# A change to a kernel

A Trainium2 kernel in raw Bass. Each change is traced through the code before it is run; then its result is given, and at the end why.

## The inputs

From the reference program:

~~~python
D_MODEL = 1024
BATCH = 1
SEQ = 512
DEPTH = 1
PLE_DIM = 256
HEAD_DIM = 64
MOBA_HEADS = 8
MOBA_BLOCK = 256
MOBA_TOPK = 3
MOBA_Q_CHUNK = 16
DIFF_HEADS = 4
DIFF_V_DIM = 2 * HEAD_DIM
ROPE_THETA = 500000.0
ROPE_DIM = HEAD_DIM // 4
DENSE_Q_BLOCK = 128
EPS = 1e-6
MOBA_W = MOBA_HEADS * HEAD_DIM
DIFF_QK_W = DIFF_HEADS * 2 * HEAD_DIM
DIFF_W = DIFF_HEADS * DIFF_V_DIM
MIX_W = MOBA_W + DIFF_W
SPLIT_SIZES = (MOBA_W, MOBA_W, MOBA_W, DIFF_QK_W, DIFF_QK_W, DIFF_W, MIX_W)
PROJ_W = sum(SPLIT_SIZES)
kernel_name = "hybrid_moba_diffattn_gated_ple"
_drawn_inputs = setup_inputs
def setup_inputs(seed: int = 0) -> dict:
    key = jax.random.key(seed)
    ks = jax.random.split(key, 14)
    f32 = jnp.float32
    nrm = lambda k, shape, s: jax.random.normal(k, shape, f32) * s
    return {
        "x": nrm(ks[0], (BATCH, SEQ, D_MODEL), 1.0),
        "p": nrm(ks[1], (DEPTH, BATCH, SEQ, PLE_DIM), 1.0),
        "w_in": nrm(ks[2], (DEPTH, D_MODEL, PROJ_W), D_MODEL ** -0.5),
        "w_out": nrm(ks[3], (DEPTH, MIX_W, D_MODEL), MIX_W ** -0.5),
        "g_mix": 1.0 + nrm(ks[4], (DEPTH, D_MODEL), 0.02),
        "diff_lq1": nrm(ks[5], (DEPTH, HEAD_DIM), 0.1),
        "diff_lk1": nrm(ks[6], (DEPTH, HEAD_DIM), 0.1),
        "diff_lq2": nrm(ks[7], (DEPTH, HEAD_DIM), 0.1),
        "diff_lk2": nrm(ks[8], (DEPTH, HEAD_DIM), 0.1),
        "g_subln": 1.0 + nrm(ks[9], (DEPTH, DIFF_V_DIM), 0.02),
        "w_ple": nrm(ks[10], (DEPTH, PLE_DIM, D_MODEL), PLE_DIM ** -0.5),
        "w_ple_gate": nrm(ks[11], (DEPTH, D_MODEL, D_MODEL), D_MODEL ** -0.5),
        "g_ple": 1.0 + nrm(ks[12], (DEPTH, D_MODEL), 0.02),
        "g_final": 1.0 + nrm(ks[13], (D_MODEL,), 0.02),
    }
def setup_inputs(seed=0):
    import zlib
    import numpy as np
    out = dict(_drawn_inputs(seed))
    spreads = {}
    factors = {'g_mix': 4.607,
     'diff_lq1': 200.0,
     'diff_lq2': 3.226,
     'diff_lk2': 4.96,
     'g_subln': 24.585,
     'g_ple': 200.0,
     'g_final': 20.62,
     'p': 3.633,
     'w_ple': 3.626,
     'w_ple_gate': 5.163}
    for name, (base, spread) in spreads.items():
        noise = np.random.default_rng([zlib.crc32(name.encode()), seed]).standard_normal(out[name].shape)
        drawn = base * np.exp(spread * noise) if base else spread * noise
        out[name] = __import__('jax').numpy.asarray(drawn.astype(out[name].dtype))
    for name, factor in factors.items():
        out[name] = (out[name] * factor).astype(out[name].dtype)
    return out
~~~

## The kernel

This version passes the check below. Parts that the changes do not touch are left out, as marked.

~~~python
import numpy as np
import concourse.bass as bass
from concourse import mybir
from concourse.alu_op_type import AluOpType as ALU
from contextlib import ExitStack
D_MODEL, SEQ, PLE_DIM, HEAD_DIM = 1024, 512, 256, 64
MOBA_HEADS, MOBA_BLOCK, MOBA_TOPK, DIFF_HEADS = 8, 256, 3, 4
ROPE_THETA, ROPE_DIM = 500000.0, 16
EPS = 1e-6
LAMBDA_INIT = 0.8 - 0.6 * 1.0
P = 128
assert min(MOBA_TOPK, SEQ // MOBA_BLOCK) == SEQ // MOBA_BLOCK
def build_program(nc, x_t, x, p_t, w_in, w_out, w_gate, w_ple, g_mix, g_ple, g_subln, g_final, lams,
# ... lines 14 to 17 left out
    KT = D_MODEL // P
    ST = SEQ // P
    NU = D_MODEL // P
    MOBA_UNITS = MOBA_HEADS * HEAD_DIM // P
    NH = D_MODEL // SEQ
    HALF = HEAD_DIM
    Q, K, Z, V = range(4)
# ... lines 25 to 29 left out
    SCALE = float(HEAD_DIM) ** -0.5
    T_IN = 0
    T_PLE = T_IN + 4 * NU
    T_P = T_PLE + 2
    T_OUT = T_P + 1
    T_GATE = T_OUT + NH * KT // 2
    T_ALL = T_GATE + NH * KT // 2
    RAW = 4
    ctx = ExitStack()
    with ctx:
        def sb(name, shape, dt=f32):
            return ctx.enter_context(nc.sbuf_tensor(name, shape, dt))
        def sem(name):
            return ctx.enter_context(nc.semaphore(name))
        wsplit = sb("wsplit", [P, 4, 2, 1024], f32r)
# ... lines 45 to 54 stand in the diff
                  wsplit[:, :, :, :].rearrange("p a s c -> p (a s c)")]
        wgate_n = [csplit[:, 0:8192], wsplit[:, :, :, :].rearrange("p a s c -> p (a s c)")]
# ... lines 57 to 63 left out
        raw = sb("raw", [P, RAW, 1024])
        hbuf = sb("hbuf", [P, 4096])
        tbuf = sb("tbuf", [P, 4096])
        xt_raw = hbuf[:, :].rearrange("p (k c) -> p k c", k=KT)
        probs = hbuf[:, 0:2560].rearrange("p (m c) -> p m c", m=2)
        zbuf = hbuf[:, 2560:4096].rearrange("p (b c) -> p b c", b=3)
        h = hbuf[:, :].rearrange("p (s d) -> p s d", s=ST)
        shuf = tbuf[:, 0:1024].rearrange("p (b c) -> p b c", b=2)
        rot = tbuf[:, 1024:2048].rearrange("p (b c) -> p b c", b=2)
        rope_r = tbuf[:, 2048:3072].rearrange("p (b c) -> p b c", b=2)
        rstd = tbuf[:, 3072:3584]
        ztanh = tbuf[:, 3584:4096]
        pe = tbuf[:, :].rearrange("p (s d) -> p s d", s=ST)
# ... lines 77 to 83 stand in the diff
        gm = sb("gm", [P, KT])
        gp = sb("gp", [P, KT])
        gs = sb("gs", [P, 1])
        gs8 = sb("gs8", [P, 1])
        lam_in = sb("lam_in", [P, 4, HEAD_DIM])
        lam_pr = sb("lam_pr", [P, 2, HEAD_DIM])
# ... lines 90 to 96 stand in the diff
        rinv = sb("rinv", [P, ST, 2])
        ssq = sb("ssq", [P, ST, 2])
        ssa = sb("ssa", [P, ST])
        hrs = sb("hrs", [P, ST])
        fsq = sb("fsq", [P, ST, 2])
        fsa = sb("fsa", [P, ST])
        frs = sb("frs", [P, ST])
        def ps(name):
            return ctx.enter_context(nc.psum_tensor(name, [P, 2, SEQ], f32))
        pj, sc, tr, ou = ps("pj"), ps("sc"), ps("tr"), ps("ou")
# ... lines 107 to 137 stand in the diff
            for first, to, stride, n in pt_blocks(step):
                src = tr[:, :, first * P:(first + n) * P].rearrange("p m (b c) -> p m b c", b=n)
                dst = store.rearrange("p m (b c) -> p m b c", c=P)[:, :, to:to + stride * (n - 1) + 1:stride, :]
# ... lines 141 to 152 left out
            return ITEMS.index((kind, n, t))
        block = ctx.enter_context(nc.Block())
# ... lines 155 to 163 stand in the diff
                    src = w_ple[(j - T_PLE) * P:(j - T_PLE + 1) * P, :]
                elif j < T_OUT:
                    dst, src = halves, p_t.rearrange("(k p) c -> p k c", k=2)
                else:
                    w, t = (w_out, j - T_OUT) if j < T_GATE else (w_gate, j - T_GATE)
                    n, c = divmod(t, KT // 2)
# ... lines 170 to 177 stand in the diff
            for j in range(T_GATE, T_ALL):
                load_tile(j)
            for t in range(ST):
                sp.wait_ge(f_out, t + 1)
                sp.dma_start(out[t * P:(t + 1) * P, :], h[:, t, :]).then_inc(stored, 16)
            sp.wait_ge(stored, 16 * ST)
        @block.tensor
        def _(pe_eng):
# ... lines 186 to 197 stand in the diff
                    mm(o, w_h, usplit[:, 1, kt, :], start=False, stop=False)
                    last = mm(o, w_l, usplit[:, 0, kt, :], start=False, stop=kt == KT - 1)
# ... lines 200 to 206 stand in the diff
                    c = 0
                    for q in STEP_TILES[step]:
# ... lines 209 to 213 left out
                last.then_inc(scores, 1)
            def turn_probs(u, step):
                n = 3 * u + step
                pe_eng.wait_ge(probs_ready, n + 1)
                if n:
                    pe_eng.wait_ge(p_lo, n)
# ... lines 220 to 234 left out
            def weigh_values(u):
# ... lines 236 to 240 left out
                for m in range(2 if moba else 1):
                    for kt in range(ST):
# ... lines 243 to 246 left out
                        if moba:
                            v = vsplit[:, kt, m * P:(m + 1) * P]
                            mm(o, v, ph, start=first, stop=False)
                            last = mm(o, v, pl, start=False, stop=end)
                        else:
                            mm(o, vsplit[:, kt, 0:P], ph, start=first, stop=False)
# ... lines 253 to 265 stand in the diff
                    pe_eng.wait_ge(pe_read, g - 1)
                o = pj[:, g % 2, :]
# ... lines 268 to 274 left out
            def bank_free(i):
# ... lines 276 to 285 left out
                else:
                    pe_eng.wait_ge(o_read, NU)
            def accumulate(i, left, region, kts):
# ... lines 289 to 295 left out
                if kts[-1] == KT - 1:
                    last.then_inc(item, 1)
            def mix_out(i, kts):
# ... lines 299 to 305 stand in the diff
                _, n, t = ITEMS[i]
                bank_free(i)
                pe_eng.wait_ge(h_read, nth(number("out", n, t)))
                for b in range(4):
                    c = n * SEQ + b * P
                    last = nc.tensor.transpose(banks[BANK[i]][:, b * P:(b + 1) * P], h[:, t, c:c + P], ident)
                last.then_inc(item, 1)
# ... lines 313 to 335 stand in the diff
                    weigh_values(u - 2)
                project(u, V)
# ... lines 338 to 341 left out
                    square_sum(u - 2)
                if u >= 1:
# ... lines 344 to 349 stand in the diff
            turn_probs(NU - 2, 2)
            embed(4)
# ... lines 352 to 358 left out
            turn_values(NU - 1)
            mix_out(0, range(0, 2))
# ... lines 361 to 371 stand in the diff
                mix_out(i, range(7, 8))
# ... lines 373 to 379 left out
        @block.scalar
# ... lines 381 to 387 stand in the diff
                    act.wait_ge(item, 1 + number("out", 1, 3))
                elif j >= T_GATE:
                    act.wait_ge(pv, NU)
                elif j >= T_OUT + KT // 2:
                    act.wait_ge(pe_mm, ST * NH)
                elif j >= T_OUT:
                    act.wait_ge(proj, 4 * NU)
                hi = split_target(j)[0]
                if j < T_GATE:
                    A(hi, raw[:, j % RAW, :], ACT.Copy).then_inc(w_hi, 1)
                else:
                    for k in range(2):
                        kt = 2 * ((j - T_GATE) % (KT // 2)) + k
                        last = A(hi[:, k * SEQ:(k + 1) * SEQ], raw[:, j % RAW, k * SEQ:(k + 1) * SEQ], ACT.Copy, scale=gp[:, kt:kt + 1])
                    last.then_inc(w_hi, 1)
            def exponentials(u, step):
                act.wait_ge(maxes, 3 * u + step + 1)
                if u:
                    act.wait_ge(ptrans, 3 * u + step - 2)
                c = 0
                for q in STEP_TILES[step]:
                    n = (q + 1) * P
                    for m in range(2):
                        last = A(probs[:, m, STEP_COL[step] + c:STEP_COL[step] + c + n], sc[:, m, c:c + n], ACT.Exp,
                                 bias=nmax[:, q, m:m + 1], accum_out=rsum[:, q, m:m + 1])
                    c += n
                last.then_inc(exps, 1)
            def probs_hi(u, step):
                act.wait_ge(ptrans, 3 * u + step + 1)
                if step == 0 and u:
                    act.wait_ge(pv, u)
# ... lines 419 to 435 stand in the diff
                    act.wait_ge(pv, u)
                if u < MOBA_UNITS:
                    dst = vsplit[:, :, :].rearrange("p k (m i d) -> p k m i d", m=2, i=2)[:, :, :, 0, :]
                    src = ou[:, 0, :].rearrange("p (k m d) -> p k m d", k=ST, m=2)
                else:
                    dst = vsplit[:, :, 0:P]
                    src = ou[:, 0, :].rearrange("p (k d) -> p k d", k=ST)
                A(dst, src, ACT.Copy).then_inc(v_hi, 1)
            def output_copy(u):
                act.wait_ge(pv, u + 1)
                if u < MOBA_UNITS:
                    if u:
                        act.wait_ge(o_read, u)
                    A(o_tmp[0:HALF, :], ou[HALF:P, 0, :], ACT.Copy)
                    A(o_tmp[HALF:P, :], ou[0:HALF, 1, :], ACT.Copy).then_inc(o_half, 1)
# ... lines 451 to 459 stand in the diff
                    act.wait_ge(z_done, u)
                A(ztanh, zbuf[:, u % 3, :], ACT.Tanh).then_inc(z_tanh, 1)
            def y_round(u):
                act.wait_ge(y_ready, u + 1)
                A(ysplit[:, 0, u, :], o_sb[:, :], ACT.Copy).then_inc(y_hi, 1)
            def embed_read(g):
                t, n = divmod(g, NH)
                act.wait_ge(pe_mm, g + 1)
                if g == 0:
                    act.wait_ge(qk_lo, NU)
                    act.wait_ge(pj_read, 4 * NU)
                A(pe[:, t, n * SEQ:(n + 1) * SEQ], pj[:, g % 2, :], ACT.Copy, scale=0.5).then_inc(pe_read, 1)
            def h_square(k):
                _, n, t = [x for x in ITEMS if x[0] == "out"][k]
# ... lines 474 to 480 stand in the diff
                act.wait_ge(item, i + 1)
                A(usplit[:, 0, 4 * n:4 * n + 4, t * P:(t + 1) * P], banks[BANK[i]].rearrange("p (b c) -> p b c", b=4),
                  ACT.Copy).then_inc(ht_hi, 1)
            def gate_tanh(k):
# ... lines 485 to 492 left out
                A((o_sb, o_tmp)[k % 2][:, :], banks[BANK[i]], ACT.Tanh, scale=hrs[:, t:t + 1]).then_inc(g_tanh, 1)
            def f_square(k):
# ... lines 495 to 503 stand in the diff
            act.dma_start(lam_in[:, :, :], lams.partition_broadcast(P)).then_inc(small_in, 16)
            act.dma_start(gp[:, :], g_ple).then_inc(small_in, 16)
            act.dma_start(gs[:, :], g_subln).then_inc(small_in, 16)
# ... lines 507 to 561 stand in the diff
            embed_read(4)
            exponentials(NU - 1, 1)
            embed_read(5)
            output_copy(NU - 2)
# ... lines 566 to 572 stand in the diff
            weights_hi(T_OUT + 3)
# ... lines 574 to 580 stand in the diff
                weights_hi(j)
# ... lines 582 to 599 left out
        @block.vector
# ... lines 601 to 607 stand in the diff
                else:
                    for k in range(2):
                        kt, c = 2 * ((j - T_GATE) % (KT // 2)) + k, slice(k * SEQ, (k + 1) * SEQ)
                        last = V_.scalar_tensor_tensor(lo[:, c], raw[:, j % RAW, c], gp[:, kt:kt + 1], hi[:, c].bitcast(f32),
                                                       ALU.mult, ALU.subtract)
                    last.then_inc(w_lo, 1)
            def rope_start(u, t):
                n = 2 * u + t
# ... lines 616 to 630 stand in the diff
            def v_scale(u):
# ... lines 632 to 638 stand in the diff
                d = sc[:, :, 0:SEQ].rearrange("p m (b c) -> p m b c", c=P)
                if step == 0:
                    for m in range(2):
                        last = V_.tensor_tensor(d[:, m, 0:3:2, :], d[:, m, 0:3:2, :], mask.unsqueeze(1).broadcast_to([P, 2, P]), ALU.add)
                    last.then_inc(masked, 1)
                else:
                    b = STEP_W[step] // P - 1
                    V_.tensor_tensor(d[:, :, b, :], d[:, :, b, :], mask.unsqueeze(1).broadcast_to([P, 2, P]), ALU.add).then_inc(masked, 1)
                dve.wait_ge(masked, n + 1)
                c = 0
                for q in STEP_TILES[step]:
                    last = V_.tensor_reduce(nmax[:, q, :], sc[:, :, c:c + (q + 1) * P], AX.X, ALU.max, negate=True)
                    c += (q + 1) * P
                last.then_inc(maxes, 1)
            def reciprocals(u, step):
# ... lines 654 to 658 left out
                if u >= MOBA_UNITS:
# ... lines 660 to 663 left out
                    V_.tensor_scalar(rinv[:, tiles, 1:2], rinv[:, tiles, 1:2], nlam[:, 0:1], None, ALU.mult).then_inc(recips, 1)
            def combine(u, step):
                n = 3 * u + step
                dve.wait_ge(weighted, n - STEPS * MOBA_UNITS + 1)
# ... lines 668 to 673 left out
            def probs_lo(u, step):
                dve.wait_ge(p_hi, 3 * u + step + 1)
                moba = u < MOBA_UNITS
# ... lines 677 to 692 stand in the diff
                    v = vsplit[:, :, :].rearrange("p k (m i d) -> p k m i d", m=2, i=2)
                    src = ou[:, 0, :].rearrange("p (k m d) -> p k m d", k=ST, m=2)
                    for m in range(2):
                        last = V_.tensor_tensor(v[:, :, m, 1, :], src[:, :, m, :], v[:, :, m, 0, :].bitcast(f32), ALU.subtract)
                    last.then_inc(v_lo, 1)
                else:
                    src = ou[:, 0, :].rearrange("p (k d) -> p k d", k=ST)
                    V_.tensor_tensor(vsplit[:, :, P:2 * P], src, vsplit[:, :, 0:P].bitcast(f32), ALU.subtract).then_inc(v_lo, 1)
            def output_sum(u):
                dve.wait_ge(o_half, u + 1)
                if u:
                    dve.wait_ge(y_lo, u)
                V_.tensor_tensor(o_sb[0:HALF, :], ou[0:HALF, 0, :], o_tmp[0:HALF, :], ALU.add)
# ... lines 706 to 717 stand in the diff
            def residual(k):
# ... lines 719 to 724 left out
                V_.tensor_tensor(h[:, t, c], banks[BANK[i]], h[:, t, c], ALU.add).then_inc(h_read, 1)
            def h_turned_lo(k):
# ... lines 727 to 730 left out
                V_.tensor_tensor(usplit[:, 1, a[1], a[2]], banks[BANK[i]].rearrange("p (b c) -> p b c", b=4),
                                 usplit[:, 0, a[1], a[2]].bitcast(f32), ALU.subtract).then_inc(ht_lo, 1)
            def gate_add(k):
# ... lines 734 to 736 left out
                V_.scalar_tensor_tensor(g, g, 1.0, pe[:, t, c], ALU.add, ALU.mult).then_inc(g_mul, 1)
                dve.wait_ge(g_mul, k + 1)
                V_.tensor_tensor(h[:, t, c], h[:, t, c], g, ALU.add).then_inc(g_add, 1)
# ... lines 740 to 769 stand in the diff
            last.then_inc(tab_done, 1)
            dve.wait_ge(tab_done, 1)
            def inverses(u, step):
                reciprocals(u, step)
# ... lines 774 to 804 stand in the diff
                    probs_lo(u - 1, 0)
                    values_lo(u - 1)
# ... lines 807 to 822 stand in the diff
            probs_lo(NU - 1, 0)
            inverses(NU - 1, 2)
# ... lines 825 to 834 stand in the diff
            for j in range(T_OUT + 6, T_GATE):
                weights_lo(j)
# ... lines 837 to 856 left out
        def _(pool):
            G = nc.gpsimd
            own = [0]
            def link(ins):
                own[0] += 1
                ins.then_inc(pool_own, 1)
                pool.wait_ge(pool_own, own[0])
# ... lines 864 to 868 left out
            def normalise(u, step):
                n = 3 * u + step
                moba = u < MOBA_UNITS
                pool.wait_ge(recips, n + 1 if moba else 2 * n + 2 - STEPS * MOBA_UNITS)
                c = STEP_COL[step]
                for q in STEP_TILES[step]:
                    w = slice(c, c + (q + 1) * P)
                    for m in (0, 1) if moba else (1,):
                        last = G.tensor_scalar(probs[:, m, w], probs[:, m, w], rinv[:, q, m:m + 1], 1.0, ALU.mult, ALU.mult)
                    c += (q + 1) * P
                last.then_inc(probs_ready if moba else weighted, 1)
# ... lines 880 to 882 left out
            def gate_output(u):
                pool.wait_ge(o_read, u + 1)
                pool.wait_ge(z_done, u + 1)
                G.tensor_tensor(o_sb[:, :], o_sb[:, :], zbuf[:, u % 3, :], ALU.mult).then_inc(y_ready, 1)
            def inverse_rms(to, a, b, tmp, done, half):
                link(G.tensor_tensor(tmp, a, b, ALU.add))
                link(G.tensor_scalar(tmp, tmp, 1.0 / D_MODEL, EPS, ALU.mult, ALU.add))
                if half:
                    link(G.tensor_tensor(tmp, tmp, mhalf[:, 0:tmp.shape[1]], ALU.pow))
                    G.tensor_scalar(to, tmp, 0.5, 1.0, ALU.mult, ALU.mult).then_inc(done, 1)
                else:
                    G.tensor_tensor(to, tmp, mhalf[:, 0:tmp.shape[1]], ALU.pow).then_inc(done, 1)
            for kt in range(1, KT, 2):
                pool.wait_ge(u_lo, kt + 1)
# ... lines 897 to 909 stand in the diff
                    normalise(u - 1, 1)
                if u - 2 >= MOBA_UNITS:
# ... lines 912 to 917 stand in the diff
            for t in range(ST):
                pool.wait_ge(f_sq, ST + t + 1)
                inverse_rms(frs[:, t:t + 1], fsq[:, t, 0:1], fsq[:, t, 1:2], fsa[:, t:t + 1], f_rstd, False)
def kernel(**inputs):
# ... lines 922 to 930 left out
    w_in = np.stack([w[:, :, c:c + P] for c in starts])
    w_in = w_in.reshape(units, 4, D_MODEL // P, P, P).transpose(0, 3, 1, 2, 4)
# ... lines 933 to 955 left out
~~~

## The check

Each version is built for the chip and then run in the instruction-level simulator with its race detector on. The run must end, and the outputs must be finite and agree with the reference within bounds. A version can fail by a data race, a semaphore race, a deadlock, NaN or inf, wrong values, a read of memory that it has not written, or a refusal by the build. The simulator fills memory that was never written with NaN and refuses most reads of bytes that still belong to an earlier tile.

## Change 1, to the kernel above

~~~diff
--- before.py
+++ after.py
@@ -45,10 +45,12 @@
         usplit = sb("usplit", [P, 2, KT, SEQ], f32r)
         csplit = sb("csplit", [P, 9216], f32r)
         ysplit = sb("ysplit", [P, 2, NU, SEQ], f32r)
+        qksplit = sb("qksplit", [P, 2, 2, SEQ], f32r)
         vsplit = sb("vsplit", [P, ST, 2 * P], f32r)
         pt_hi = csplit[:, 0:3072].rearrange("p (m c) -> p m c", m=2)
         pt_lo = csplit[:, 3072:6144].rearrange("p (m c) -> p m c", m=2)
         qs = csplit[:, 6144:7168].rearrange("p (m c) -> p m c", m=2)
+        kst = csplit[:, 7168:9216].rearrange("p (i m c) -> p i m c", i=2, m=2)
         k_hi = csplit[:, 7168:8192].rearrange("p (m c) -> p m c", m=2)
         k_lo = csplit[:, 8192:9216].rearrange("p (m c) -> p m c", m=2)
         wout_n = [usplit[:, :, :, :].rearrange("p s k c -> p (s k c)"),
@@ -77,7 +79,7 @@
         v_t = sb("v_t", [P, SEQ])
         o_sb = sb("o_sb", [P, SEQ])
         o_tmp = sb("o_tmp", [P, SEQ])
-        sq = sb("sq", [P, 2, SEQ])
+        xsum = sb("xsum", [P, SEQ])
         gfin = sb("gfin", [P, D_MODEL])
         cst = sb("cst", [P, 3 * P])
         ident, mask, ones = cst[:, 0:P], cst[:, P:2 * P], cst[:, 2 * P:3 * P]
@@ -90,7 +92,7 @@
         lam_s = sb("lam_s", [P, 2])
         lam_e = sb("lam_e", [P, 2])
         nlam = sb("nlam", [P, 1])
-        eps = sb("eps", [P, 1])
+        rms4 = sb("rms4", [P, ST])
         mhalf = sb("mhalf", [P, ST])
         nmax = sb("nmax", [P, ST, 2])
         rsum = sb("rsum", [P, ST, 2])
@@ -107,31 +109,32 @@
         banks = [pj[:, 0, :], pj[:, 1, :], sc[:, 0, :], sc[:, 1, :],
                  tr[:, 0, :], tr[:, 1, :], ou[:, 0, :], ou[:, 1, :]]
         raw_in = [sem(f"raw_in{i}") for i in range(RAW)]
+        w0_in = [sem(f"w0_in{i}") for i in range(4)]
         xt_in = [sem(f"xt_in{k}") for k in range(KT)]
         x_in = [sem(f"x_in{t}") for t in range(ST)]
-        gm_in, small_in, cst_in, rope_in, stored = [sem(n) for n in "gm_in small_in cst_in rope_in stored".split()]
-        u_hi, u_lo, x_sq, x_sum, x_ms, x_std, x_rstd, tab_done = [
-            sem(n) for n in "u_hi u_lo x_sq x_sum x_ms x_std x_rstd tab_done".split()]
-        lam_prod, lam_sum, lam_exp, lam_done, gs_done, set_done = [
-            sem(n) for n in "lam_prod lam_sum lam_exp lam_done gs_done set_done".split()]
-        w_hi, w_lo, proj, pj_read, turned, roped, qk_hi, qk_lo = [
-            sem(n) for n in "w_hi w_lo proj pj_read turned roped qk_hi qk_lo".split()]
+        gm_in, w0_hi, w0_lo, small_in, cst_in, rope_in, stored = [sem(n) for n in "gm_in w0_hi w0_lo small_in cst_in rope_in stored".split()]
+        u_hi, u_lo, x_sq, x_sum, x_ms, x_mean, x_rstd, x_wide, x_bc, rstd_done, tab_done = [
+            sem(n) for n in "u_hi u_lo x_sq x_sum x_ms x_mean x_rstd x_wide x_bc rstd_done tab_done".split()]
+        lam_prod, lam_sum, lam_exp, lam_done, gs_done = [
+            sem(n) for n in "lam_prod lam_sum lam_exp lam_done gs_done".split()]
+        w_hi, w_lo, proj, pj_read, turned, roped, qk_hi, qk_lo, stacked = [
+            sem(n) for n in "w_hi w_lo proj pj_read turned roped qk_hi qk_lo stacked".split()]
         scores, masked, maxes, exps, recips, weighted, probs_ready, ptrans, p_hi, p_lo = [
             sem(n) for n in "scores masked maxes exps recips weighted probs_ready ptrans p_hi p_lo".split()]
-        vtrans, v_hi, v_lo, pv, o_half, o_read, o_sq, o_ms, o_std, o_inv, o_norm = [
-            sem(n) for n in "vtrans v_hi v_lo pv o_half o_read o_sq o_ms o_std o_inv o_norm".split()]
+        vtrans, v_hi, v_lo, pv, o_half, o_read, o_sq, o_ms, o_mean, o_rstd, o_wide, o_bc = [
+            sem(n) for n in "vtrans v_hi v_lo pv o_half o_read o_sq o_ms o_mean o_rstd o_wide o_bc".split()]
         z_tanh, z_done, y_ready, y_hi, y_lo = [sem(n) for n in "z_tanh z_done y_ready y_hi y_lo".split()]
         pe_mm, pe_read, item, h_read, h_sq, h_rstd, ht_hi, ht_lo = [
             sem(n) for n in "pe_mm pe_read item h_read h_sq h_rstd ht_hi ht_lo".split()]
         g_tanh, g_mul, g_add, f_sq, f_rstd, f_out, pool_own = [
             sem(n) for n in "g_tanh g_mul g_add f_sq f_rstd f_out pool_own".split()]
+        def pj_bank(j):
+            return sc[:, j - 2, :] if j in (Z, V) else pj[:, j % 2, :]
         def split_target(j):
             if j < T_OUT:
                 return wsplit[:, j % 4, 0, :], wsplit[:, j % 4, 1, :]
             t, region = (j - T_OUT, wout_n) if j < T_GATE else (j - T_GATE, wgate_n)
             return chunk(region[t // (KT // 2)], t % (KT // 2))
-        def raw_ready(eng, j):
-            eng.wait_ge(raw_in[j % RAW], 16 * (j // RAW + 1))
         def pt_blocks(step):
             return [[(0, 0, 1, 2), (2, 5, 1, 1)], [(0, 2, 4, 3)], [(0, 3, 4, 3), (3, 8, 1, 1)]][step]
         def pt_views(store, step):
@@ -155,9 +158,18 @@
         @block.sync
         def _(sp):
             def load_tile(j):
-                if j >= RAW:
-                    sp.wait_ge(w_lo, j - RAW + 1)
+                if j == RAW:
+                    sp.wait_ge(w0_lo, 4)
+                elif j > RAW:
+                    sp.wait_ge(w_lo, j - RAW)
                 dst, halves = raw[:, j % RAW, :], raw[:, j % RAW, :].rearrange("p (k c) -> p k c", k=2)
+                if j == 0:
+                    for c in range(4):
+                        w = slice(256 * c, 256 * c + 256)
+                        sp.dma_start(dst[:, w], w_in[0, :, 0, w]).then_inc(w0_in[c], 16)
+                        k = 2 * c + 1
+                        sp.dma_start(xt_raw[:, k, :], x_t[k * P:(k + 1) * P, :]).then_inc(xt_in[k], 16)
+                    return
                 if j < T_PLE:
                     src = w_in[j // 4, :, j % 4, :]
                 elif j < T_P:
@@ -170,8 +182,20 @@
                     dst = halves
                     src = w[2 * c * P:(2 * c + 2) * P, n * SEQ:(n + 1) * SEQ].rearrange("(k p) c -> p k c", k=2)
                 sp.dma_start(dst, src).then_inc(raw_in[j % RAW], 16)
+            def stack_qk(u):
+                sp.wait_ge(qk_lo, 2 * u + 2)
+                if u:
+                    sp.wait_ge(scores, 3 * u)
+                for m in range(2):
+                    a = slice(m * HALF, (m + 1) * HALF)
+                    for i in range(2):
+                        to = slice(i * HALF, (i + 1) * HALF)
+                        sp.dma_start(qs[to, m, :].bitcast(f32), qksplit[a, 0, i, :].bitcast(f32)).then_inc(stacked, 16)
+                        sp.dma_start(kst[to, :, m, :].bitcast(f32), qksplit[a, 1, :, :].bitcast(f32)).then_inc(stacked, 16)
             for j in range(T_GATE):
                 load_tile(j)
+                if j % 4 == 1 and 2 <= j // 4 <= NU + 1:
+                    stack_qk(j // 4 - 2)
             sp.wait_ge(y_ready, NU)
             for t in range(ST):
                 sp.dma_start(h[:, t, :], x[t * P:(t + 1) * P, :]).then_inc(x_in[t], 16)
@@ -186,12 +210,14 @@
             mm = nc.tensor.matmul
             def project(u, t):
                 j = 4 * u + t
-                pe_eng.wait_ge(w_lo, j + 1)
-                if j >= 2:
-                    pe_eng.wait_ge(pj_read, j - 1)
-                o = pj[:, j % 2, :]
+                if j:
+                    pe_eng.wait_ge(w_lo, j)
+                if j >= 4:
+                    pe_eng.wait_ge(pj_read, max(j - 1, 4) if j > 5 else j - 3)
+                o = pj_bank(j)
                 for kt in range(KT):
                     if j == 0:
+                        pe_eng.wait_ge(w0_lo, kt // 2 + 1)
                         pe_eng.wait_ge(u_lo, kt + 1)
                     w_h, w_l = (wsplit[:, j % 4, i, kt * P:(kt + 1) * P] for i in range(2))
                     mm(o, w_h, usplit[:, 0, kt, :], start=kt == 0, stop=False)
@@ -200,7 +226,9 @@
                 last.then_inc(proj, 1)
             def score(u, step):
                 if step == 0:
-                    pe_eng.wait_ge(qk_lo, u + 1)
+                    pe_eng.wait_ge(stacked, 128 * (u + 1))
+                    if u == 0:
+                        pe_eng.wait_ge(pj_read, 4)
                 if 3 * u + step:
                     pe_eng.wait_ge(exps, 3 * u + step)
                 for m in range(2):
@@ -253,13 +281,25 @@
                             mm(o, vsplit[:, kt, 0:P], pl, start=False, stop=False)
                             last = mm(o, vsplit[:, kt, P:2 * P], ph, start=False, stop=end)
                 last.then_inc(pv, 1)
+            def sums_by_token(src, done):
+                for t in range(ST):
+                    last = mm(ou[:, 1, t:t + 1], src[:, t * P:(t + 1) * P], ones[:, 0:1], start=t == 0, stop=t == ST - 1,
+                              skip_group_check=True)
+                last.then_inc(done, 1)
+            def to_all_partitions(src, done):
+                for t in range(ST):
+                    last = mm(ou[:, 1, t * P:(t + 1) * P], src[:, t * P:(t + 1) * P], ident, start=True, stop=True)
+                last.then_inc(done, 1)
             def square_sum(u):
                 pe_eng.wait_ge(o_sq, u - MOBA_UNITS + 1)
-                mm(ou[:, 1, :], ones, o_tmp[:, :], start=True, stop=True).then_inc(o_ms, 1)
+                sums_by_token(o_tmp, o_ms)
+            def spread_rms(u):
+                pe_eng.wait_ge(o_wide, u - MOBA_UNITS + 1)
+                to_all_partitions(o_tmp, o_bc)
             def embed(g):
                 t, n = divmod(g, NH)
                 if g == 0:
-                    pe_eng.wait_ge(w_lo, T_OUT)
+                    pe_eng.wait_ge(w_lo, T_OUT - 1)
                 if g < 2:
                     pe_eng.wait_ge(pj_read, 4 * NU - 1 + g)
                 else:
@@ -299,7 +339,7 @@
                 n = ITEMS[i][1]
                 if kts[0] == 0:
                     bank_free(i)
-                pe_eng.wait_ge(w_lo, T_OUT + n * KT // 2 + kts[-1] // 2 + 1)
+                pe_eng.wait_ge(w_lo, T_OUT + n * KT // 2 + kts[-1] // 2)
                 pe_eng.wait_ge(y_lo, kts[-1] + 1)
                 accumulate(i, ysplit, wout_n[n], kts)
             def turn_h(i):
@@ -313,23 +353,28 @@
             def gate(i):
                 _, n, t = ITEMS[i]
                 bank_free(i)
-                pe_eng.wait_ge(w_lo, T_GATE + (n + 1) * KT // 2)
+                pe_eng.wait_ge(w_lo, T_GATE + (n + 1) * KT // 2 - 1)
                 pe_eng.wait_ge(ht_lo, nth(number("turn", 1, t)))
                 accumulate(i, usplit, wgate_n[n], range(KT))
             for u in range(NU):
                 project(u, Q)
                 if u >= 2:
                     turn_probs(u - 2, 1)
+                if u - 3 >= MOBA_UNITS:
+                    spread_rms(u - 3)
                 project(u, K)
                 if u == 0:
                     pe_eng.wait_ge(cst_in, 16)
                     pe_eng.wait_ge(x_sum, KT - 1)
-                    mm(ou[:, 1, :], ones, sq[:, 0, :], start=True, stop=True).then_inc(x_ms, 1)
+                    sums_by_token(xsum, x_ms)
                 if u >= 2:
                     turn_probs(u - 2, 2)
                 if u >= 1:
                     score(u - 1, 0)
                 project(u, Z)
+                if u == 0:
+                    pe_eng.wait_ge(x_wide, 1)
+                    to_all_partitions(xsum, x_bc)
                 if u >= 1:
                     score(u - 1, 1)
                 if u >= 2:
@@ -344,6 +389,7 @@
                     turn_values(u - 1)
             embed(0), embed(1)
             turn_probs(NU - 2, 1)
+            spread_rms(NU - 3)
             embed(2)
             score(NU - 1, 0)
             embed(3)
@@ -361,11 +407,13 @@
             turn_probs(NU - 1, 1)
             mix_out(0, range(2, 6))
             turn_probs(NU - 1, 2)
+            spread_rms(NU - 2)
             mix_out(1, range(0, 6))
             weigh_values(NU - 1)
             mix_out(2, range(0, 6))
             square_sum(NU - 1)
             mix_out(3, range(0, 6))
+            spread_rms(NU - 1)
             for i in range(4):
                 mix_out(i, range(6, 7))
             for i in range(4):
@@ -381,7 +429,7 @@
         def _(act):
             A = nc.scalar.activation
             def weights_hi(j):
-                raw_ready(act, j)
+                act.wait_ge(raw_in[j % RAW], 16 * (j // RAW + (j % RAW > 0)))
                 if 4 <= j < T_OUT:
                     act.wait_ge(proj, j - 3)
                 elif j >= T_GATE + KT // 2:
@@ -419,17 +467,11 @@
                 for src, dst in per_map(pt_views(pt_hi, step), u < MOBA_UNITS):
                     last = A(dst, src, ACT.Copy)
                 last.then_inc(p_hi, 1)
-            def qk_stack_hi(u):
-                act.wait_ge(roped, 2 * u + 1)
+            def qk_hi_of(u, t):
+                act.wait_ge(roped, 2 * u + t + 1)
                 if u:
-                    act.wait_ge(scores, 3 * u)
-                A(qs[0:HALF, 0, :], rot[0:HALF, 0, :], ACT.Copy, scale=SCALE)
-                A(qs[HALF:P, 1, :], rot[HALF:P, 0, :], ACT.Copy, scale=SCALE)
-                act.wait_ge(roped, 2 * u + 2)
-                for m in range(2):
-                    for half in range(2):
-                        last = A(k_hi[half * HALF:(half + 1) * HALF, m, :], rot[m * HALF:(m + 1) * HALF, 1, :], ACT.Copy)
-                last.then_inc(qk_hi, 1)
+                    act.wait_ge(stacked, 128 * u)
+                A(qksplit[:, t, 0, :], rot[:, t, :], ACT.Copy, scale=(SCALE, 1.0)[t]).then_inc(qk_hi, 1)
             def values_hi(u):
                 act.wait_ge(vtrans, u + 1)
                 if u:
@@ -451,9 +493,9 @@
                 else:
                     act.wait_ge(y_lo, u)
                     A(o_sb[:, :], ou[:, 0, :], ACT.Copy).then_inc(o_half, 1)
-            def output_std(u):
+            def output_mean(u):
                 act.wait_ge(o_ms, u - MOBA_UNITS + 1)
-                A(o_tmp[:, :], ou[:, 1, :], ACT.Sqrt, bias=eps[:, 0:1], scale=1.0 / P).then_inc(o_std, 1)
+                A(rms4[:, :], ou[:, 1, 0:ST], ACT.Copy, scale=1.0 / P).then_inc(o_mean, 1)
             def z_gate(u):
                 act.wait_ge(pj_read, 4 * u + Z + 1)
                 if u:
@@ -474,7 +516,7 @@
                 act.wait_ge(h_read, k + 1)
                 if k:
                     act.wait_ge(h_sq, k)
-                A(sq[:, 1, :], h[:, t, n * SEQ:(n + 1) * SEQ], ACT.Square, accum_out=ssq[:, t, n:n + 1]).then_inc(h_sq, 1)
+                A(v_t[:, :], h[:, t, n * SEQ:(n + 1) * SEQ], ACT.Square, accum_out=ssq[:, t, n:n + 1]).then_inc(h_sq, 1)
             def h_turned_hi(k):
                 i = [x for x in range(len(ITEMS)) if ITEMS[x][0] == "turn"][k]
                 _, n, t = ITEMS[i]
@@ -495,9 +537,9 @@
                 _, n, t = [x for x in ITEMS if x[0] == "gate"][k]
                 act.wait_ge(g_add, k + 1)
                 act.wait_ge(f_sq, k) if k else act.wait_ge(h_sq, ST * NH)
-                A(sq[:, 1, :], h[:, t, n * SEQ:(n + 1) * SEQ], ACT.Square, accum_out=fsq[:, t, n:n + 1]).then_inc(f_sq, 1)
+                A(v_t[:, :], h[:, t, n * SEQ:(n + 1) * SEQ], ACT.Square, accum_out=fsq[:, t, n:n + 1]).then_inc(f_sq, 1)
             act.dma_start(gm[:, :], g_mix).then_inc(gm_in, 16)
-            for kt in range(KT):
+            for kt in range(0, KT, 2):
                 act.dma_start(xt_raw[:, kt, :], x_t[kt * P:(kt + 1) * P, :]).then_inc(xt_in[kt], 16)
             act.dma_start(cst[:, :], consts).then_inc(cst_in, 16)
             act.dma_start(rope_r, rope.rearrange("b p c -> p b c")).then_inc(rope_in, 16)
@@ -507,55 +549,56 @@
             act.dma_start(gfin[:, :], g_final.partition_broadcast(P)).then_inc(small_in, 16)
             act.wait_ge(gm_in, 16)
             for kt in range(KT):
+                if kt % 2 == 0:
+                    w = slice(128 * kt, 128 * kt + 256)
+                    act.wait_ge(w0_in[kt // 2], 16)
+                    A(wsplit[:, 0, 0, w], raw[:, 0, w], ACT.Copy).then_inc(w0_hi, 1)
                 act.wait_ge(xt_in[kt], 16)
                 A(usplit[:, 0, kt, :], xt_raw[:, kt, :], ACT.Copy, scale=gm[:, kt:kt + 1]).then_inc(u_hi, 1)
-                if kt == 2:
-                    weights_hi(0)
-                if kt % 2 == 1 and kt > 1:
-                    act.wait_ge(u_lo, kt - 2)
-                    A(xt_raw[:, kt - 3, :], xt_raw[:, kt - 3, :], ACT.Square).then_inc(x_sq, 1)
             weights_hi(1)
-            for kt in (KT - 2,):
+            for kt in range(0, KT, 2):
                 act.wait_ge(u_lo, kt + 1)
                 A(xt_raw[:, kt, :], xt_raw[:, kt, :], ACT.Square).then_inc(x_sq, 1)
             weights_hi(2)
             act.wait_ge(x_ms, 1)
-            act.wait_ge(set_done, 1)
-            A(rstd, ou[:, 1, :], ACT.Sqrt, bias=eps[:, 0:1], scale=1.0 / D_MODEL).then_inc(x_std, 1)
+            A(rms4[:, :], ou[:, 1, 0:ST], ACT.Copy, scale=1.0 / D_MODEL).then_inc(x_mean, 1)
             act.wait_ge(lam_sum, 1)
             A(lam_e[:, :], lam_s[:, :], ACT.Exp).then_inc(lam_exp, 1)
+            act.wait_ge(x_bc, 1)
+            A(rstd, ou[:, 1, :], ACT.Copy).then_inc(rstd_done, 1)
             for u in range(NU):
                 if u >= 2:
                     probs_hi(u - 2, 1)
                 weights_hi(4 * u + 3)
+                if u >= 2:
+                    probs_hi(u - 2, 2)
+                if u >= 1:
+                    exponentials(u - 1, 0)
+                qk_hi_of(u, Q)
                 if u >= 3:
                     y_round(u - 3)
-                if u >= 2:
-                    probs_hi(u - 2, 2)
-                if u >= 1:
-                    exponentials(u - 1, 0)
                 weights_hi(4 * u + 4)
                 if u >= 1:
                     exponentials(u - 1, 1)
                 if u >= 2:
                     output_copy(u - 2)
                 z_gate(u)
+                qk_hi_of(u, K)
                 weights_hi(4 * u + 5)
                 if u >= 1:
                     exponentials(u - 1, 2)
                     probs_hi(u - 1, 0)
                 if u - 2 >= MOBA_UNITS:
-                    output_std(u - 2)
+                    output_mean(u - 2)
                 if u >= 1:
                     values_hi(u - 1)
-                qk_stack_hi(u)
                 weights_hi(4 * u + 6)
             embed_read(0), embed_read(1)
             probs_hi(NU - 2, 1)
-            y_round(NU - 3)
             embed_read(2)
             weights_hi(T_OUT)
             exponentials(NU - 1, 0)
+            y_round(NU - 3)
             embed_read(3)
             probs_hi(NU - 2, 2)
             weights_hi(T_OUT + 1)
@@ -566,7 +609,7 @@
             exponentials(NU - 1, 2)
             probs_hi(NU - 1, 0)
             embed_read(6), embed_read(7)
-            output_std(NU - 2)
+            output_mean(NU - 2)
             values_hi(NU - 1)
             weights_hi(T_OUT + 2)
             probs_hi(NU - 1, 1)
@@ -574,7 +617,7 @@
             y_round(NU - 2)
             probs_hi(NU - 1, 2)
             output_copy(NU - 1)
-            output_std(NU - 1)
+            output_mean(NU - 1)
             weights_hi(T_OUT + 4), weights_hi(T_OUT + 5)
             y_round(NU - 1)
             for j in range(T_OUT + 6, T_GATE + KT // 2):
@@ -601,7 +644,7 @@
         def _(dve):
             V_ = nc.vector
             def weights_lo(j):
-                dve.wait_ge(w_hi, j + 1)
+                dve.wait_ge(w_hi, j)
                 hi, lo = split_target(j)
                 if j < T_GATE:
                     V_.tensor_tensor(lo, raw[:, j % RAW, :], hi.bitcast(f32), ALU.subtract).then_inc(w_lo, 1)
@@ -616,15 +659,15 @@
                 dve.wait_ge(proj, 4 * u + t + 1)
                 if u:
                     dve.wait_ge(roped, n - 1)
-                    dve.wait_ge(qk_lo, u)
-                o = pj[:, (4 * u + t) % 2, :]
+                    dve.wait_ge(qk_lo, n - 1)
+                o = pj_bank(4 * u + t)
                 V_.stream_shuffle(shuf[:, t, :], o, [*range(8, 16), *range(8), *range(16, 32)])
                 V_.tensor_tensor(rot[:, t, :], o, rope_r[:, 0, :], ALU.mult).then_inc(pj_read, 1)
             def z_scale(u):
                 dve.wait_ge(proj, 4 * u + Z + 1)
                 if u >= 3:
                     dve.wait_ge(y_ready, u - 2)
-                V_.scalar_tensor_tensor(zbuf[:, u % 3, :], pj[:, (4 * u + Z) % 2, :], 0.5, rstd, ALU.mult, ALU.mult).then_inc(pj_read, 1)
+                V_.scalar_tensor_tensor(zbuf[:, u % 3, :], pj_bank(4 * u + Z), 0.5, rstd, ALU.mult, ALU.mult).then_inc(pj_read, 1)
             def z_silu(u):
                 dve.wait_ge(z_tanh, u + 1)
                 V_.scalar_tensor_tensor(zbuf[:, u % 3, :], ztanh, 1.0, zbuf[:, u % 3, :], ALU.add, ALU.mult).then_inc(z_done, 1)
@@ -632,7 +675,7 @@
                 dve.wait_ge(proj, 4 * u + V + 1)
                 if u:
                     dve.wait_ge(vtrans, u)
-                V_.tensor_tensor(v_t[:, :], pj[:, (4 * u + V) % 2, :], rstd, ALU.mult).then_inc(pj_read, 1)
+                V_.tensor_tensor(v_t[:, :], pj_bank(4 * u + V), rstd, ALU.mult).then_inc(pj_read, 1)
             def maxima(u, step):
                 n = 3 * u + step
                 dve.wait_ge(scores, n + 1)
@@ -677,16 +720,10 @@
                 for (src, dst), (_, hi) in zip(per_map(pt_views(pt_lo, step), moba), per_map(pt_views(pt_hi, step), moba)):
                     last = V_.tensor_tensor(dst, src, hi.bitcast(f32), ALU.subtract)
                 last.then_inc(p_lo, 1)
-            def qk_stack_lo(u):
-                dve.wait_ge(qk_hi, u + 1)
-                q, k = rot[:, 0, :], rot[:, 1, :]
-                V_.scalar_tensor_tensor(qs[HALF:P, 0, :], q[0:HALF], SCALE, qs[0:HALF, 0, :].bitcast(f32), ALU.mult, ALU.subtract)
-                V_.scalar_tensor_tensor(qs[0:HALF, 1, :], q[HALF:P], SCALE, qs[HALF:P, 1, :].bitcast(f32), ALU.mult, ALU.subtract)
-                for m in range(2):
-                    a = slice(m * HALF, (m + 1) * HALF)
-                    for half in range(2):
-                        last = V_.tensor_tensor(k_lo[half * HALF:(half + 1) * HALF, m, :], k[a], k_hi[a, m, :].bitcast(f32), ALU.subtract)
-                last.then_inc(qk_lo, 1)
+            def qk_lo_of(u, t):
+                dve.wait_ge(qk_hi, 2 * u + t + 1)
+                V_.scalar_tensor_tensor(qksplit[:, t, 1, :], rot[:, t, :], (SCALE, 1.0)[t], qksplit[:, t, 0, :].bitcast(f32),
+                                        ALU.mult, ALU.subtract).then_inc(qk_lo, 1)
             def values_lo(u):
                 dve.wait_ge(v_hi, u + 1)
                 if u < MOBA_UNITS:
@@ -706,12 +743,14 @@
                 V_.tensor_tensor(o_sb[HALF:P, :], ou[HALF:P, 1, :], o_tmp[HALF:P, :], ALU.add).then_inc(o_read, 1)
             def output_norm(u):
                 k = u - MOBA_UNITS
-                dve.wait_ge(o_std, k + 1)
-                V_.reciprocal(o_tmp[:, :], o_tmp[:, :]).then_inc(o_inv, 1)
-                dve.wait_ge(o_inv, k + 1)
+                dve.wait_ge(o_bc, k + 1)
                 if k == 0:
                     dve.wait_ge(gs_done, 1)
-                V_.scalar_tensor_tensor(o_sb[:, :], o_sb[:, :], gs8[:, 0:1], o_tmp[:, :], ALU.mult, ALU.mult).then_inc(o_read, 1)
+                V_.scalar_tensor_tensor(o_sb[:, :], o_sb[:, :], gs8[:, 0:1], ou[:, 1, :], ALU.mult, ALU.mult).then_inc(o_read, 1)
+            def widen_rms(u):
+                dve.wait_ge(o_rstd, u - MOBA_UNITS + 1)
+                V_.tensor_copy(o_tmp[:, :].rearrange("p (t c) -> p t c", t=ST),
+                               rms4[:, :].unsqueeze(2).broadcast_to([P, ST, P])).then_inc(o_wide, 1)
             def y_rest(u):
                 dve.wait_ge(y_hi, u + 1)
                 V_.tensor_tensor(ysplit[:, 1, u, :], o_sb[:, :], ysplit[:, 0, u, :].bitcast(f32), ALU.subtract).then_inc(y_lo, 1)
@@ -740,30 +779,34 @@
             def final_scale(t):
                 dve.wait_ge(f_rstd, t + 1)
                 V_.scalar_tensor_tensor(h[:, t, :], h[:, t, :], frs[:, t:t + 1], gfin[:, :], ALU.mult, ALU.mult).then_inc(f_out, 1)
-            V_.memset(eps[:, :], EPS).then_inc(set_done, 1)
             for kt in range(KT):
+                if kt % 2 == 0:
+                    w = slice(128 * kt, 128 * kt + 256)
+                    dve.wait_ge(w0_hi, kt // 2 + 1)
+                    V_.tensor_tensor(wsplit[:, 0, 1, w], raw[:, 0, w], wsplit[:, 0, 0, w].bitcast(f32), ALU.subtract).then_inc(w0_lo, 1)
                 dve.wait_ge(u_hi, kt + 1)
                 V_.scalar_tensor_tensor(usplit[:, 1, kt, :], xt_raw[:, kt, :], gm[:, kt:kt + 1], usplit[:, 0, kt, :].bitcast(f32),
                                         ALU.mult, ALU.subtract).then_inc(u_lo, 1)
-                if kt == 3:
-                    weights_lo(0)
             weights_lo(1)
             for kt in range(1, KT):
                 dve.wait_ge(x_sq, kt // 2 + 1)
                 dve.wait_ge(pool_own, (kt + 1) // 2)
                 if kt > 1:
                     dve.wait_ge(x_sum, kt - 1)
-                a = xt_raw[:, 0, :] if kt == 1 else sq[:, 0, :]
-                V_.tensor_tensor(sq[:, 0, :], a, xt_raw[:, kt, :], ALU.add).then_inc(x_sum, 1)
+                a = xt_raw[:, 0, :] if kt == 1 else xsum[:, :]
+                V_.tensor_tensor(xsum[:, :], a, xt_raw[:, kt, :], ALU.add).then_inc(x_sum, 1)
             weights_lo(2)
             dve.wait_ge(small_in, 64)
             V_.tensor_tensor(lam_pr[:, :, :], lam_in[:, 0:3:2, :], lam_in[:, 1:4:2, :], ALU.mult).then_inc(lam_prod, 1)
             dve.wait_ge(lam_prod, 1)
             V_.tensor_reduce(lam_s[:, :], lam_pr[:, :, :], AX.X, ALU.add).then_inc(lam_sum, 1)
             V_.tensor_scalar(gs8[:, :], gs[:, :], 1.0 - LAMBDA_INIT, None, ALU.mult).then_inc(gs_done, 1)
-            dve.wait_ge(x_std, 1)
-            V_.reciprocal(rstd, rstd).then_inc(x_rstd, 1)
             dve.wait_ge(x_rstd, 1)
+            V_.tensor_copy(xsum[:, :].rearrange("p (t c) -> p t c", t=ST),
+                           rms4[:, :].unsqueeze(2).broadcast_to([P, ST, P])).then_inc(x_wide, 1)
+            dve.wait_ge(lam_exp, 1)
+            V_.tensor_scalar(nlam[:, :], lam_e[:, 1:2], lam_e[:, 0:1], LAMBDA_INIT, ALU.subtract, ALU.subtract).then_inc(lam_done, 1)
+            dve.wait_ge(rstd_done, 1)
             dve.wait_ge(rope_in, 16)
             for i in range(2):
                 last = V_.tensor_tensor(rope_r[:, i, :], rope_r[:, i, :], rstd, ALU.mult)
@@ -774,31 +817,33 @@
                 if u >= MOBA_UNITS:
                     combine(u, step)
             for u in range(NU):
-                rope_start(u, Q)
                 if u >= 2:
                     probs_lo(u - 2, 1)
+                if u - 3 >= MOBA_UNITS:
+                    widen_rms(u - 3)
+                rope_start(u, Q)
                 weights_lo(4 * u + 3)
+                rope_start(u, K)
+                if u >= 1:
+                    maxima(u - 1, 0)
+                if u >= 2:
+                    probs_lo(u - 2, 2)
+                if u >= 1:
+                    inverses(u - 1, 0)
                 if u - 3 >= MOBA_UNITS:
                     output_norm(u - 3)
-                rope_start(u, K)
-                if u >= 2:
-                    probs_lo(u - 2, 2)
-                if u >= 1:
-                    maxima(u - 1, 0)
-                    inverses(u - 1, 0)
+                qk_lo_of(u, Q)
+                weights_lo(4 * u + 4)
+                z_scale(u)
+                if u >= 1:
+                    maxima(u - 1, 1)
+                    inverses(u - 1, 1)
                 if u >= 3:
                     y_rest(u - 3)
-                if u == 0:
-                    dve.wait_ge(lam_exp, 1)
-                    V_.tensor_scalar(nlam[:, :], lam_e[:, 1:2], lam_e[:, 0:1], LAMBDA_INIT, ALU.subtract, ALU.subtract).then_inc(lam_done, 1)
-                weights_lo(4 * u + 4)
-                z_scale(u)
-                if u >= 1:
-                    maxima(u - 1, 1)
-                    inverses(u - 1, 1)
                 if 0 <= u - 2 < MOBA_UNITS:
                     output_sum(u - 2)
                 z_silu(u)
+                qk_lo_of(u, K)
                 weights_lo(4 * u + 5)
                 if u >= 1:
                     maxima(u - 1, 2)
@@ -807,16 +852,16 @@
                 v_scale(u)
                 if u >= 1:
                     inverses(u - 1, 2)
-                qk_stack_lo(u)
                 weights_lo(4 * u + 6)
             probs_lo(NU - 2, 1)
+            widen_rms(NU - 3)
             output_norm(NU - 3)
-            y_rest(NU - 3)
             weights_lo(T_OUT)
             maxima(NU - 1, 0)
             inverses(NU - 1, 0)
             probs_lo(NU - 2, 2)
             weights_lo(T_OUT + 1)
+            y_rest(NU - 3)
             maxima(NU - 1, 1)
             inverses(NU - 1, 1)
             maxima(NU - 1, 2)
@@ -825,10 +870,12 @@
             values_lo(NU - 1)
             weights_lo(T_OUT + 2)
             probs_lo(NU - 1, 1)
+            widen_rms(NU - 2)
             weights_lo(T_OUT + 3)
+            probs_lo(NU - 1, 2)
             output_norm(NU - 2)
-            probs_lo(NU - 1, 2)
             y_rest(NU - 2)
+            widen_rms(NU - 1)
             output_norm(NU - 1)
             weights_lo(T_OUT + 4), weights_lo(T_OUT + 5)
             y_rest(NU - 1)
@@ -897,13 +944,20 @@
                 own[0] += 1
                 G.tensor_tensor(xt_raw[:, kt, :], xt_raw[:, kt, :], xt_raw[:, kt, :], ALU.mult).then_inc(pool_own, 1)
             link(G.memset(mhalf[:, :], -0.5))
+            def token_rms(mean_done, count, done):
+                pool.wait_ge(mean_done, count)
+                link(G.tensor_scalar(rms4[:, :], rms4[:, :], 1.0, EPS, ALU.mult, ALU.add))
+                G.tensor_tensor(rms4[:, :], rms4[:, :], mhalf[:, :], ALU.pow).then_inc(done, 1)
+            token_rms(x_mean, 1, x_rstd)
             for u in range(NU + 2):
+                if u - 3 >= MOBA_UNITS:
+                    token_rms(o_mean, u - 3 - MOBA_UNITS + 1, o_rstd)
                 if u < NU:
                     rope_finish(u, Q)
+                if 1 <= u <= NU:
+                    normalise(u - 1, 0)
                 if u >= 3:
                     gate_output(u - 3)
-                if 1 <= u <= NU:
-                    normalise(u - 1, 0)
                 if u < NU:
                     rope_finish(u, K)
                 if 1 <= u <= NU:
@@ -912,6 +966,7 @@
                     output_square(u - 2)
                 if 1 <= u <= NU:
                     normalise(u - 1, 2)
+            token_rms(o_mean, NU - MOBA_UNITS, o_rstd)
             gate_output(NU - 1)
             pool.wait_ge(h_sq, ST * NH)
             inverse_rms(hrs[:, :], ssq[:, :, 0], ssq[:, :, 1], ssa[:, :], h_rstd, True)
~~~

### Trace

1. Hunks in order.
 - Allocations: adds `qksplit` (8192 B per partition) and the view `kst`; `sq` (4096 B) becomes `xsum` (2048 B); `eps` becomes `rms4`.
 - Semaphores: `w0_in`, `w0_hi`, `w0_lo`, `stacked`, `x_wide`, `x_bc`, `o_wide`, `o_bc` and others. `pj_bank` sends j = 2, 3 to the `sc` banks.
 - Sync queue: tile 0 goes in four chunks; `stack_qk(u)` issues eight DMAs.
 - TensorE: counts shift by one; `sums_by_token` and `to_all_partitions` use `ou[:, 1]`.
 - ScalarE: `qk_hi_of`, `output_mean`, new order; squares go to `v_t`.
 - VectorE: `qk_lo_of`, `widen_rms`, new `output_norm`, new order in the loop and the tail.
 - GpSimd: `token_rms`, and `gate_output` after `normalise(u - 1, 0)`.

2. Space. wsplit, usplit, ysplit 3 × 32768 = 98304; csplit 36864 gives 135168; qksplit 8192 and vsplit 4096 give 147456; raw, hbuf, tbuf 49152 give 196608; v_t, o_sb, o_tmp, xsum 8192 give 204800; gfin 4096, cst 1536, lam_in 1024, lam_pr 512 give 211968. The small tensors add 348 B: 212316. The Trainium skill's SBUF page leaves about 208 KiB = 212992. Even with the 18 small ones padded to 32 B the sum is 212544. The printed allocations fit.

3. Shifted weight counts. Tile 0 now counts in `w0_lo`, so `w_lo` equals j after tile j. `project` waits `w_lo, j`; `embed` waits `T_OUT - 1` = 34; mix waits `T_OUT + n * KT // 2 + kts[-1] // 2`. Loads: j = 4 waits `w0_lo, 4`, j = 5 waits `w_lo, 1`. `raw_in[0]` is first raised by j = 4, and `16 * (j // RAW + (j % RAW > 0))` gives 16 there, and 32 for j = 5. All consistent.

4. Banks. j = 2 and 3 write `sc`; j = 4 waits `pj_read` 1, j = 5 waits 2, j = 6 waits 5. `score(0, 0)` waits `pj_read, 4`, so both `sc` reads precede it. Closed.

5. Token sums. The first matmul clears the bank's bits and later columns overwrite, as the Trainium skill's PSUM page states. `ou[:, 1, 0:ST]` is read after `x_ms`. GpSimd applies the power to SBUF `rms4`; `xsum[p, t, c] = rms4[p, t]`, and the product with `ident` gives `rms4[n, t]` on every partition. The chain x_ms, x_mean, x_rstd, x_wide, x_bc, rstd_done has no overtaking reader.

6. Stacking. Each `stack_qk(u)` adds 8 × 16 = 128. `qk_hi_of(u)` waits `128 * u` and stack u waits `qk_lo, 2 * u + 2`, so no two units' DMAs are in flight together. `stack_qk(7)` falls at j = 37, below T_GATE = 43. For m = 1 the high and low halves of `qs` swap places, but `k_hi` and `k_lo` fill both halves alike; the score matmul lines are left out. Sync is not stuck: stack u stands after load 4u+9, and `qk_lo_of(u, K)` needs only tiles through 4u+4.

7. Stale count: `embed_read(0)` still waits `qk_lo, NU` = 8 where the total is now 16. Does it overwrite `rot` early? `embed_read(0)` and `(1)` write only `shuf`. `rot[:, 1]` is written by `embed_read(3)`, after `exponentials(7, 0)`, whose chain runs through scores, stacked 1024 and `qk_lo` 16. For `rot[:, 0]`, `pj_read` 32 comes from `v_scale(7)`, later on VectorE's queue, which the skill calls strict FIFO. Not a clear fault.

8. Loop body at u = 7: `widen_rms(4)` needs `o_rstd` 1, which needs `o_mean` 1, raised by ScalarE at u = 6. TensorE's `spread_rms(4)` follows. `output_norm(4)` raises `o_read` to 5; `gate_output(4)` and `y_round(4)` come after `qk_hi_of(7, Q)`; `y_rest(4)` follows. The loop progresses. Reuse of `o_tmp` and `rms4` is held by `y_lo` through `output_copy`.

9. Tail, VectorE order: `probs_lo(NU - 1, 1)`, `widen_rms(NU - 2)`, `weights_lo(T_OUT + 3)`, then the moved `probs_lo(NU - 1, 2)`, then `output_norm(NU - 2)`, `y_rest(NU - 2)`. The moved call begins with `dve.wait_ge(p_hi, 3 * u + step + 1)` = 24. Who raises `p_hi` to 24? Each `probs_hi` call raises it once, so the 24th is `probs_hi(7, 2)`.

10. ScalarE's tail: `weights_hi(T_OUT + 3)`, the context lines with `y_round(NU - 2)`, then `probs_hi(NU - 1, 2)`. So `probs_hi(7, 2)` stands behind `y_round(6)`, which does `act.wait_ge(y_ready, u + 1)` = 7. `y_ready` is raised only by `gate_output`; its seventh is `gate_output(6)`, which opens with `pool.wait_ge(o_read, u + 1)` = 7.

11. `o_read` by unit: `output_sum` for 0 to 3 gives 4, `output_norm` for 4 and 5 gives 6, and the seventh increment is `output_norm(6)`. That stands on VectorE's queue after `probs_lo(7, 2)`. Does any other line raise `o_read`? In the printed code only these two `then_inc(o_read, 1)` sites act, once per unit. The old order had `output_norm(NU - 2)` ahead of `probs_lo(NU - 1, 2)`, which let unit 6's gate go first.

12. The ring is closed: VectorE waits for `p_hi` 24 from ScalarE, ScalarE for `y_ready` 7 from GpSimd, GpSimd for `o_read` 7 from VectorE behind its own wait. Queues issue in order, so no timing opens it. TensorE also stops, at `weigh_values(7)`, for want of the last `p_lo`.

13. Weighing: space, counts, banks and stacking hold on the printed lines; the stale `qk_lo` wait is at most a possible race. The cycle in the tail is certain on every schedule, so the run is expected to stop with the engines waiting on each other.

Verdict before the run: it deadlocks (chance of passing: 3 in 100).

### Result

The version deadlocked.

~~~text
DeadlockException: Deadlock detected!
simulate(): machine quiescent with 19 timeline(s) still parked — deadlock:
  core 0 I-1733: parked on SemWait { wait: SyncWait { sync_type: semaphore, id: 161, ant_name: Some("p_lo"), wait_mode: sem_ge_imm, wait_value: Some(24), wait_reg: None }, receive_overhead_ns: 12 }
  core 0 I-221: parked on SemWait { wait: SyncWait { sync_type: semaphore, id: 176, ant_name: Some("y_ready"), wait_mode: sem_ge_imm, wait_value: Some(8), wait_reg: None }, receive_overhead_ns: 0 }
  core 0 I-2723: parked on SemWait { wait: SyncWait { sync_type: semaphore, id: 176, ant_name: Some("y_ready"), wait_mode: sem_ge_imm, wait_value: Some(7), wait_reg: None }, receive_overhead_ns: 8 }
  core 0 I-3550: parked on SemWait { wait: SyncWait { sync_type: semaphore, id: 160, ant_name: Some("p_hi"), wait_mode: sem_ge_imm, wait_value: Some(24), wait_reg: None }, receive_overhead_ns: 7 }
[cut]
~~~

## Trying a fix

Steps 9 to 12 found it: `p_hi` 24 is VectorE in `probs_lo(NU - 1, 2)`, `y_ready` 7 is ScalarE in `y_round(NU - 2)`, `p_lo` 24 is TensorE, and `y_ready` 8 is Sync. The list is cut after these four. `output_norm(NU - 2)` must again precede that call.

~~~diff
--- before.py
+++ after.py
@@ -873,6 +873,6 @@
             widen_rms(NU - 2)
             weights_lo(T_OUT + 3)
+            output_norm(NU - 2)
             probs_lo(NU - 1, 2)
-            output_norm(NU - 2)
             y_rest(NU - 2)
             widen_rms(NU - 1)
~~~

`output_norm(NU - 2)` needs only `o_bc` 3, from `spread_rms(NU - 2)`, which stands ahead of the stopped `weigh_values(NU - 1)`. It raises `o_read` to 7, so `gate_output`, `y_round` and `probs_hi(NU - 1, 2)` follow. No count or space changes. The unrun rest of the tail is the risk: `spread_rms(NU - 1)` stands behind `mix_out(3, range(0, 6))`, whose bank wait is left out, and values are compared for the first time. A pass is likely. Chance of passing: 86 in 100.

The patched version passed the check.

The run confirms the order for this build, its values and the race detector; the patched version was not run on a chip. The patch cures the ring and gives up one moved call's earlier place. "must again precede that call" is too strong: on ScalarE, `probs_hi(NU - 1, 2)` ahead of `y_round(NU - 2)` would also break the ring. "`p_lo` 24 is TensorE" rests on left-out lines, likely `weigh_values(NU - 1)`.

## Why change 1 failed

The deciding rule comes from the code and the Trainium skill's TensorE page: a wait blocks everything later on its engine's strict-FIFO queue. Before the change ScalarE had the same order, but VectorE issued `output_norm(NU - 2)` ahead of `probs_lo(NU - 1, 2)`, so unit 6's gate never depended on the rounding of the last probabilities, `p_hi` 24. A chip would hang too (not run).

The trace in hindsight. The verdict before the run was right, and steps 9 to 12 decided it. Step 7's doubt, `qk_lo, NU` = 8 against a total of 16, remains in the patched version, and the race detector let it through there. The increments that this wait does not count come later on the same VectorE queue than those it counts, so they do not race with it; `rot` is not overwritten early either, since `embed_read(0)` also waits `pj_read` 32, which `v_scale(7)` raises behind both `qk_lo_of` calls of unit 7 on VectorE's queue. Step 8 says that `gate_output(4)` comes after `qk_hi_of(7, Q)`; the two stand on different queues, and the printed lines order only `y_round(4)` after it, which leaves the verdict as it is. The space sum of step 2 agrees with a build that went on to run. Step 12's `weigh_values(7)` rests on left-out lines; the message confirms a wait for the last `p_lo` without naming the call.

To carry over. When calls are reordered on one engine's queue, follow every wait of the call moved forward through the other engines' queue orders, and check that no producer on the way stands behind work that needs a call now placed after it.
